# A change to a kernel

A Trainium2 kernel in raw Bass. Each change is traced through the code before it is run; then its result is given, and at the end why.

## The inputs

From the reference program:

~~~python
D_MODEL = 1024
BATCH = 1
SEQ = 256
DEPTH = 1
HEAD_DIM = 64
H_SB = 6
H_MOBA = 5
H_DSA = 5
W_SB = H_SB * HEAD_DIM
W_MOBA = H_MOBA * HEAD_DIM
W_DSA = H_DSA * HEAD_DIM
MOBA_BLOCK = 256
MOBA_TOPK = 3
MOBA_Q_CHUNK = 64
DSA_TOPK_MAX = 256
IDX_HEADS = 8
IDX_DIM = 64
Q_BLOCK = 128
D_FF = -(-8 * D_MODEL // (3 * 256)) * 256
N_BRANCH = 3
D_IN = 3 * W_SB + 3 * W_MOBA + 3 * W_DSA + IDX_HEADS * IDX_DIM + IDX_DIM + IDX_HEADS + N_BRANCH * D_MODEL
RMS_EPS = 1e-6
NEG_BIG = -1e30
ALIBI_HEADS = H_MOBA + H_DSA
kernel_name = "hybrid_sb_moba_dsa_adaln_sandwich"
_drawn_inputs = setup_inputs
def setup_inputs(seed: int = 0) -> dict:
    key = jax.random.key(seed)
    ks = jax.random.split(key, 16)
    nrm = lambda k, shape, s: jax.random.normal(k, shape, jnp.float32) * s
    L, D = DEPTH, D_MODEL
    return {
        "x": nrm(ks[0], (BATCH, SEQ, D), 1.0),
        "c": nrm(ks[1], (BATCH, D), 1.0),
        "w_ada": nrm(ks[2], (L, D, 6 * D), 0.5 * D ** -0.5),
        "b_ada": nrm(ks[3], (L, 6 * D), 0.01),
        "g_pre_mix": 1.0 + nrm(ks[4], (L, D), 0.02),
        "g_post_mix": 1.0 + nrm(ks[5], (L, D), 0.02),
        "w_in": nrm(ks[6], (L, D, D_IN), D ** -0.5),
        "b_gate": nrm(ks[7], (L, N_BRANCH * D), 0.01),
        "w_proj_sb": nrm(ks[8], (L, W_SB, D), W_SB ** -0.5),
        "w_proj_moba": nrm(ks[9], (L, W_MOBA, D), W_MOBA ** -0.5),
        "w_proj_dsa": nrm(ks[10], (L, W_DSA, D), W_DSA ** -0.5),
        "w_o": nrm(ks[11], (L, D, D), D ** -0.5),
        "g_pre_ffn": 1.0 + nrm(ks[12], (L, D), 0.02),
        "g_post_ffn": 1.0 + nrm(ks[13], (L, D), 0.02),
        "w_up": nrm(ks[14], (L, D, 2 * D_FF), D ** -0.5),
        "w_down": nrm(ks[15], (L, D_FF, D), D_FF ** -0.5),
    }
def setup_inputs(seed=0):
    import zlib
    import numpy as np
    out = dict(_drawn_inputs(seed))
    spreads = {}
    factors = {'b_ada': 2.875,
     'g_pre_mix': 2.873,
     'g_post_mix': 8.0,
     'b_gate': 21.505,
     'g_pre_ffn': 22.579,
     'g_post_ffn': 33.176}
    for name, (base, spread) in spreads.items():
        noise = np.random.default_rng([zlib.crc32(name.encode()), seed]).standard_normal(out[name].shape)
        drawn = base * np.exp(spread * noise) if base else spread * noise
        out[name] = __import__('jax').numpy.asarray(drawn.astype(out[name].dtype))
    for name, factor in factors.items():
        out[name] = (out[name] * factor).astype(out[name].dtype)
    return out
~~~

## The kernel

This version passes the check below. Parts that the changes do not touch are left out, as marked.

~~~python
from contextlib import ExitStack
import concourse.bass as bass
from concourse import mybir
F32 = mybir.dt.float32
F32R = mybir.dt.float32r
ALU = mybir.AluOpType
ACT = mybir.ActivationFunctionType
AX_X = mybir.AxisListType.X
P = 128
D = 1024
KC = D // P
S = 256
TT = S // P
HD = 64
# ... lines 15 to 19 left out
SCALE = HD ** -0.5
MASKED = -1e30
TAKEN = -3e38
LOWEST = -3.4e38
SLOPES = [2.0 ** (-8.0 * (i + 1) / (H_MB + H_DS)) for i in range(H_MB + H_DS)]
CAUSAL = 3 * P
BANK = 512
# ... lines 27 to 29 left out
T_QIX, T_KIX, T_QMB, T_KMB, T_QSB, T_KSB, T_QDS, T_KDS = 0, 4, 5, 8, 11, 14, 17, 20
V_MB, V_SB, V_DS = 0, W_MB, W_MB + W_SB
GATE_BLOCKS = 3 * D // BANK
MIX_BLOCKS = [(O_KIX, HD + H_IX), (O_QIX, W_IX), (O_QMB, W_MB - HD), (O_KMB - HD, HD + W_MB), (O_VMB, W_MB),
# ... lines 34 to 37 left out
PROJ_COLS = 256
N_PROJ = D // PROJ_COLS
B_PROJ = N_MIX
B_WO = B_PROJ + N_PROJ
B_FFN = B_WO + 2
FSTEP = 2 * P
N_FFN = FF // FSTEP
FIRST_BLOCK, FIRST_UNIT = 4, 10
# ... lines 46 to 49 left out
    def features(b, tile, cols, base=0):
# ... lines 51 to 73 left out
UNITS = mix_units()
# ... lines 75 to 143 left out
VEC_GATE, VEC_ADA, VEC_PRE_MIX, VEC_POST_MIX, VEC_PRE_FFN, VEC_POST_FFN, VEC_END = (
    0, 3 * KC, 9 * KC, 10 * KC, 11 * KC, 12 * KC, 13 * KC)
SIGMOID_FROM = max(EXP_AT) + 3
# ... lines 147 to 160 left out
def decoder_layer(nc, x, c, w_ada, b_ada, g_pre_mix, g_post_mix, w_in, b_gate, w_proj_sb,
                  w_proj_moba, w_proj_dsa, w_o, g_pre_ffn, g_post_ffn, w_up, w_down, out):
    ctx = ExitStack()
    with ctx:
        def sb(name, shape, dt=F32, scope=ctx):
            return scope.enter_context(nc.sbuf_tensor(name, shape, dt))
        def sem(name):
            return ctx.enter_context(nc.semaphore(name))
        raw = [sb(f"raw{i}", [P, KC * BANK]) for i in range(2)]
        whi = [sb(f"whi{i}", [P, KC * BANK], F32R) for i in range(2)]
        wlo = [sb(f"wlo{i}", [P, KC * BANK], F32R) for i in range(2)]
        xt = sb("xt", [P, TT, D])
        hcut = sb("hcut", [P, KC, 2, S], F32R)
        hhi, hlo = hcut[:, :, 0, :], hcut[:, :, 1, :]
        xn = sb("xn", [P, TT, D])
        hx = xn[:, :, :].rearrange("p t (k n) -> p t k n", n=P)
        ada_part = [xn[:, t, :] for t in range(TT)]
        diag = [xn[:, t, D - P:D] for t in range(TT)]
        gpart, gsum = [xn[:, t, :] for t in range(TT)]
        h32 = xn[:, :, :].rearrange("p t (k n) -> p (t k) n", n=S)
        ident = sb("ident", [P, P])
        ccol = sb("ccol", [P, KC])
# ... lines 183 to 188 stand in the diff
        var, root_, rinv = (sb(name, [P, 8]) for name in ("var", "root", "rinv"))
        warm = sb("warm", [P, 1])
        grow = [None, sb("grow1", [KC, P])]
        ones = sb("ones", [P, P], F32R)
        qscale = sb("qscale", [P, 6])
        mix = ExitStack()
        v = sb("v", [P, TT, D], scope=mix)
# ... lines 196 to 199 left out
        acc = sb("acc", [P, 2 * D], scope=mix)
        mrow = sb("mrow", [P, BANK], scope=mix)
# ... lines 202 to 207 left out
        vecs = sb("vecs", [P, VEC_END], scope=mix)
        score = sb("score", [P, CAUSAL], scope=mix)
        work = sb("work", [P, CAUSAL], scope=mix)
        wixt = work[0:HD + H_IX, 0:S]
        top8 = sb("top8", [P, TT, 8], scope=mix)
        bufa = [sb(f"bufa{i}", [P, CAUSAL], scope=mix) for i in range(2)]
# ... lines 214 to 219 stand in the diff
        gp = [[b[:, 0:S] for b in bufs] for bufs in ((bufa[0], bufa[1], bufp[0]), (bufp[1], buft[0], buft[1]))]
        mix.close()
        early = ExitStack()
        sb("early_pad", [P, (TT + 3 * KC // 4 + N_OCH // 4) * D + (N_OCH % 4 + FULL_OCH) * S], scope=early)
        wo_early = sb("wo_early", [P, 2, D], F32R, scope=early)
        early.close()
        start = ExitStack()
        ada = sb("ada", [P, KC, 2, BANK], scope=start)
# ... lines 228 to 230 left out
        gb = [None] + [sb(f"gb{g}", [P, D], scope=ffn) for g in (1, 2)]
        draw = [sb(f"draw{i}", [P, 2, D], scope=ffn) for i in range(2)]
        dhi = [sb(f"dhi{i}", [P, 2, D], F32R, scope=ffn) for i in range(2)]
        dlo = [sb(f"dlo{i}", [P, 2, D], F32R, scope=ffn) for i in range(2)]
# ... lines 235 to 237 left out
        flo = [sb(f"flo{i}", [P, 2, S], F32R, scope=ffn) for i in range(2)]
        ffn.close()
        psum = ctx.enter_context(nc.psum_tensor("psum", [P, 8, BANK], F32))
        bank = [psum[:, i, :] for i in range(8)]
        B_UNIT, B_Z, B_T, B_O, B_ADA = 0, 2, 4, 6, 7
# ... lines 243 to 249 stand in the diff
        x_raw_turned, root_ready, root_turned, rootrow_ready = (sem("x_raw_turned"), sem("root_ready"), sem("root_turned"),
                                                                sem("rootrow_ready"))
        row_kept, mod_turned, tmp_ready, chunk_hi, chunk_lo, chunk_done = (
            sem("row_kept"), sem("mod_turned"), sem("tmp_ready"), sem("chunk_hi"), sem("chunk_lo"), sem("chunk_done"))
        wo_in = [sem(f"wo_in{k}") for k in range(KC)]
# ... lines 255 to 260 left out
        w_hi, w_lo = sem("w_hi"), sem("w_lo")
        units = sem("units")
        unit_read = sem("unit_read")
        gemv = sem("gemv")
# ... lines 265 to 268 left out
        act_step, dve_step = sem("act_step"), sem("dve_step")
# ... lines 270 to 277 left out
        vec_in, vec_turned, vec_ready = sem("vec_in"), sem("vec_turned"), sem("vec_ready")
# ... lines 279 to 282 left out
        ln_ready, sp_ready, sp_masked, sums, a_ready, a_masked = (sem("ln_ready"), sem("sp_ready"), sem("sp_masked"),
                                                                 sem("sums"), sem("a_ready"), sem("a_masked"))
# ... lines 285 to 294 left out
        ada_dram = w_ada.rearrange("l (p k) n -> p (l k) n", k=KC)
# ... lines 296 to 309 left out
        def first_place(u):
            return bank[u // 2][:, S * (u % 2):S * (u % 2 + 1)]
        def mod_columns(half):
            return bank[6 + half][:, 0:KC].rearrange("p (c a) -> p a c", a=2)
        def block_view(buf, b):
# ... lines 315 to 319 left out
            if b < B_FFN:
                return buf[:, :].rearrange("p (k n) -> p k n", n=D)
            return buf[:, :].rearrange("p (k n) -> p k n", n=BANK)
        def block_parts(b):
            every = slice(None)
            if b == 1:
                return [(P, every, slice(P * q, P * (q + 1))) for q in range(4)]
            if b < N_MIX or b >= B_FFN:
                return [(P, slice(2 * q, 2 * q + 2), every) for q in range(4)]
            if b < B_WO:
                return [(P, slice(0, 3), every), (P, slice(3, 5), every), (P, slice(5, FULL_OCH), every),
                        (P, slice(FULL_OCH, N_OCH), every)]
            return [(P, slice(q, q + 1), every) for q in range(4)]
        gain_dram = nc.dram_tensor("gains", (3, D), F32).ap()
        GAIN_COLUMNS = [None, slice(0, KC), slice(KC, 2 * KC)]
# ... lines 335 to 337 left out
            return block_view(whi[(B_WO + half) % 2], B_WO)[:, kk, :]
        def hold(b):
            return BLOCK_DONE[b - 2] if b >= 2 else 0
        @block.sync
        def _(sp):
# ... lines 343 to 355 stand in the diff
                    sp.wait_ge(w_lo, 2 * (k - 2))
                view = chunk_view(raw, None, k)
                sp.dma_start(view[:, 0:Q_COLS], in_dram[:, k, O_QIX:O_QIX + Q_COLS]).then_inc(chunk_in[k], 16)
                heads = in_dram[:, k, O_QMB:O_QMB + 2 * W_MB].rearrange("p (a n) -> p a n", a=2)
                pairs, last = view[:, Q_COLS:CHUNK_COLS - P], view[:, CHUNK_COLS - P:CHUNK_COLS]
                sp.dma_start(pairs.rearrange("p (a n) -> p a n", a=2), heads[:, :, 0:W_MB - HD]).then_inc(chunk_in[k], 16)
                sp.dma_start(last.rearrange("p (a n) -> p a n", a=2), heads[:, :, W_MB - HD:W_MB]).then_inc(chunk_in[k], 16)
            def load(b):
                dst, arrived = raw[b % 2], raw_in[b % 2]
                if b < FIRST_BLOCK + 2:
                    sp.wait_ge(w_hi, (6, 2 * KC)[b - FIRST_BLOCK])
                    sp.wait_ge(w_lo, (6, 2 * KC)[b - FIRST_BLOCK])
                else:
                    sp.wait_ge(w_hi, 4 * (b - 1))
                    sp.wait_ge(w_lo, 4 * (b - 1))
                if b < N_MIX:
                    c0, n = MIX_BLOCKS[b]
                    if b in KEY_BLOCKS:
                        view = block_view(dst, b)
                        sp.dma_start(view[:, :, 0:n - HD], in_dram[:, :, c0 + HD:c0 + n]).then_inc(arrived, 16)
                        sp.dma_start(view[:, :, n - HD:n], in_dram[:, :, c0:c0 + HD]).then_inc(arrived, 16)
                    else:
                        sp.dma_start(block_view(dst, b), in_dram[:, :, c0:c0 + n]).then_inc(arrived, 16)
                elif b < B_WO:
                    c0 = PROJ_COLS * (b - B_PROJ)
                    view = block_view(dst, b)
                    cols = slice(c0, c0 + PROJ_COLS)
                    for w, k0, n, last in ((w_proj_sb, 0, 3, None), (w_proj_moba, 3, 2, 7), (w_proj_dsa, 5, 2, 8)):
                        sp.dma_start(view[:, k0:k0 + n, :],
                                     w[0, 0:n * P, cols].rearrange("(k p) n -> p k n", p=P)).then_inc(arrived, 16)
                        if last is not None:
                            for p0 in (0, HD):
                                sp.dma_start(view[p0:p0 + HD, last, :], w[0, n * P:n * P + HD, cols]).then_inc(arrived, 16)
                else:
# ... lines 390 to 398 stand in the diff
            def load_step(i, slot, first, third=False):
                view = block_view(raw[slot], B_FFN).rearrange("p k (a n) -> p k a n", a=2)
                if first:
                    sp.wait_ge(w_hi, 4 * (B_WO + 1 + i))
                    sp.wait_ge(w_lo, 4 * (B_WO + 1 + i))
                elif third:
                    sp.wait_ge(up_done, 4)
                else:
                    sp.wait_ge(up_hi, 4 * (i - 2))
                    sp.wait_ge(up_lo, 4 * (i - 2))
                for a in range(2):
                    sp.dma_start(view[:, :, a, :], up_dram[:, :, bass.ds(i * FSTEP + FF * a, FSTEP)]).then_inc(raw_in[slot], 16)
                if first:
                    sp.wait_ge(units, BLOCK_DONE[B_WO - 1])
                    sp.wait_ge(merged, KC)
                else:
                    sp.wait_ge(d_hi, i - 1)
                    sp.wait_ge(d_lo, i - 1)
                sp.dma_start(draw[slot][:, :, :], down_dram[:, bass.ds(2 * i, 2), :]).then_inc(down_in[slot], 16)
# ... lines 418 to 420 left out
            with sp.Fori(3, N_FFN - 1, 2) as i:
                load_step(i, 0, False)
                load_step(i + 1, 1, False)
            for t in range(TT):
                for n in range(2):
                    cols = slice(BANK * n, BANK * (n + 1))
                    sp.wait_ge(x_new, 4 + 2 * t + n + 1)
                    sp.dma_start(out_dram[:, t, cols], xt[:, t, cols]).then_inc(stored, 16)
            sp.wait_ge(stored, 16 * 2 * TT)
        @block.gpsimd
        def _(pool):
            pool.memset(ident[:, :], 0.0).then_inc(consts, 1)
            pool.wait_ge(consts, 1)
            pool.affine_select(out=ident[:, :], in_=ident[:, :], compare_op=ALU.not_equal, fill=1.0,
                               base=0, pattern=[[-1, P]], channel_multiplier=1).then_inc(ident_ready, 1)
            pool.memset(tri[:, :], -1.0).then_inc(consts, 1)
            pool.memset(neg1[:, :], -1.0).then_inc(consts, 1)
            pool.iota(bufa[0][:, 0:P].bitcast(mybir.dt.int32), pattern=[[1, P]], base=0, channel_multiplier=-1).then_inc(consts, 1)
            pool.iota(bufa[0][:, P:CAUSAL].bitcast(mybir.dt.int32), pattern=[[1, 2 * P]], base=-P, channel_multiplier=-1).then_inc(consts, 1)
            pool.wait_ge(consts, 5)
            pool.affine_select(out=tri[:, :], in_=tri[:, :], compare_op=ALU.is_ge, fill=0.0,
                               base=0, pattern=[[-1, P]], channel_multiplier=1).then_inc(consts, 1)
            pool.tensor_copy(dist[:, :], bufa[0][:, :].bitcast(mybir.dt.int32)).then_inc(consts, 1)
            pool.wait_ge(consts, 7)
            for c0 in (0, 2 * P):
                pool.affine_select(out=dist[:, c0:c0 + P], in_=dist[:, c0:c0 + P], compare_op=ALU.is_ge, fill=MASKED,
                                   base=0, pattern=[[-1, P]], channel_multiplier=1).then_inc(consts, 1)
            def load_part(n):
# ... lines 449 to 453 left out
                c0 = D * (2 * g + a)
# ... lines 455 to 463 left out
            for u in range(FIRST_UNIT, N_UNITS):
                if u == max(LOGIT_PAIR_AT):
                    pool.wait_ge(score_added, TT * H_IX)
                    for c0 in (0, 2 * P):
                        pool.affine_select(out=score[:, c0:c0 + P], in_=score[:, c0:c0 + P], compare_op=ALU.is_ge, fill=MASKED,
                                           base=0, pattern=[[-1, P]], channel_multiplier=1).then_inc(score_masked, 1)
                if u in SECOND_AT and SECOND_AT[u] in SB_NO:
# ... lines 471 to 473 left out
                    for c0 in (0, 2 * P):
                        pool.affine_select(out=buft[n % 2][:, c0:c0 + P], in_=buft[n % 2][:, c0:c0 + P], compare_op=ALU.is_gt, fill=0.0,
                                           base=0, pattern=[[1, P]], channel_multiplier=-1).then_inc(a_masked, 1)
# ... lines 477 to 514 left out
        def _(act):
            steps = [0]
            def then(ins):
                steps[0] += 1
                ins.then_inc(act_step, 1)
                act.wait_ge(act_step, steps[0])
            def cut_hi(b, q):
# ... lines 522 to 527 left out
                p, chunks, cols = block_parts(b)[q]
# ... lines 529 to 544 left out
            def modulate(t):
                act.wait_ge(x_turned, 2 * t + 1)
                act.wait_ge(col_ready, 3)
                for c in range(4):
                    ins = act.activation(hx[:, t, c, :], bank[B_TURNED[t]][:, P * c:P * (c + 1)], ACT.Identity,
                                         bias=col[1][:, 8 + c:9 + c], scale=col[2][:, c:c + 1])
                ins.then_inc(h_act, 1)
            def cut_h(t):
                tokens = slice(P * t, P * (t + 1))
                for half, ready in enumerate((h_act, h_dve)):
                    act.wait_ge(ready, t + 1)
                    act.activation(hhi[:, 4 * half:4 * half + 4, tokens], hx[:, t, 4 * half:4 * half + 4, :],
                                   ACT.Copy).then_inc(h_hi, 1)
            def keep_gain(g):
                act.wait_ge(gain_turned, g)
                act.activation(grow[g][:, :], bank[B_ADA][0:KC, 0:P], ACT.Copy).then_inc(grow_ready, 1)
            def take_unit(u):
                b, what, c0, n, dest = UNITS[u]
                src = first_place(u) if u < FIRST_UNIT else bank[B_UNIT + u % 2]
                act.wait_ge(units, 2 * (u // 2) + 2 if u < FIRST_UNIT else u + 1)
                if what == "index keys and weights":
                    act.activation(qk[0:HD, dest, :], src[0:HD, 0:S], ACT.Copy)
                    act.activation(qk[HD:2 * HD, dest, :], src[0:HD, 0:S], ACT.Copy)
                    ins = act.activation(wixt[HD:n, :], src[HD:n, 0:S], ACT.Copy)
                elif what == "features":
                    scale = SCALE if T_QSB <= dest < T_KSB else 1.0
                    if T_QMB <= dest < T_KMB:
                        scale = qscale[0:n, dest - T_QMB:dest - T_QMB + 1]
                    elif T_QDS <= dest < T_KDS:
                        scale = qscale[0:n, 3 + dest - T_QDS:4 + dest - T_QDS]
                    ins = act.activation(qk[0:n, dest, :], src[0:n, 0:S], ACT.Copy, scale=scale)
                elif what == "last head":
                    for part in range(2):
                        scale = {T_QMB + 2: SCALE / SLOPES[8], T_QDS + 2: SCALE / SLOPES[9]}.get(dest[part], 1.0)
                        ins = act.activation(qk[0:HD, dest[part], :], src[HD * part:HD * (part + 1), 0:S], ACT.Copy, scale=scale)
                elif what == "values":
                    ins = act.activation(v[:, dest[0], dest[1]:dest[1] + n], src[:, 0:n], ACT.Copy)
                else:
                    if u == FIRST_GATE:
                        act.wait_ge(vec_ready, 1)
                    ins = act.activation(gates[:, dest, :], src[:, 0:S], ACT.Sigmoid if u >= SIGMOID_FROM else ACT.Identity,
                                         bias=vecs[:, VEC_GATE + dest:VEC_GATE + dest + 1])
                ins.then_inc(unit_read, 1)
            for w, k0 in ((b_ada, VEC_ADA), (g_pre_mix, VEC_PRE_MIX), (b_gate, VEC_GATE),
# ... lines 589 to 593 left out
            act.activation(csil[:, :], ccol[:, :], ACT.Silu).then_inc(c_ready, 1)
            act.wait_ge(c_ready, 1)
            load_roots()
            act.wait_ge(x_in[0], 16)
            act.activation(squares0[0], xt[:, 0, :], ACT.Square, accum_out=ssq[:, 0, 0:1]).then_inc(ss_ready, 2)
            for i in (0, 2):
                act.wait_ge(x_raw_turned, i + 1)
# ... lines 601 to 617 stand in the diff
                    act.wait_ge(consts, 3)
                    act.activation(ones[:, :], neg1[:, :], ACT.Copy, scale=-1.0).then_inc(ones_set, 1)
                if k == 1:
                    act.preload_act_table_set("natural_log_exp_and_others")
            for q in range(4):
                cut_hi(FIRST_BLOCK, q)
            for u in range(FIRST_UNIT):
                take_unit(u)
            for u in range(FIRST_UNIT, N_UNITS):
                for b, q in PIECES_AT.get(u, []):
                    cut_hi(b, q)
                if u in EXP_AT and EXP_AT[u] in SB_NO:
# ... lines 630 to 637 left out
                    then(act.activation(e, z, ACT.Abs))
                    then(act.activation(e, e, ACT.Exp, scale=-1.0))
# ... lines 640 to 647 left out
                if u in EXP_AT and EXP_AT[u] in SOFT_NO:
# ... lines 649 to 651 left out
                    if n >= 2:
                        if n - 2 in SB_NO:
                            act.wait_ge(sums, SB_NO[n - 2] + 1)
                        else:
                            act.wait_ge(p_turned, SOFT_NO[n - 2] + 1)
                    for t, (c0, c1) in enumerate(((0, P), (P, CAUSAL))):
                        ins = act.activation(bufp[n % 2][:, c0:c1], bufa[n % 2][:, c0:c1], ACT.Exp,
                                             scale=SLOPES[2 * h + (branch == "ds")],
                                             bias=smax[:, n % 2, t:t + 1], accum_out=ssum[:, n % 2, t:t + 1])
                    ins.then_inc(exp_ready, 1)
                if u in OUTPUT_AT:
# ... lines 663 to 665 left out
                    act.activation(ohi[0:parts, ch, :], bank[B_O][0:parts, 0:S], ACT.Copy).then_inc(o_hi, len(heads))
# ... lines 667 to 775 left out
        def _(dve):
            steps = [0]
            def then(ins):
                steps[0] += 1
                ins.then_inc(dve_step, 1)
                dve.wait_ge(dve_step, steps[0])
            def cut_lo(b, q):
                dve.wait_ge(w_hi, 4 * b + q + 1)
                p, chunks, cols = block_parts(b)[q]
# ... lines 785 to 807 left out
            def spread_root(j, t):
                dve.tensor_scalar(diag[t], ident[:, :], rinv[:, j:j + 1], None, ALU.mult).then_inc(xn_ready, 1)
            def modulate(t):
                dve.wait_ge(x_turned, 2 * t + 2)
                for c in range(4, 8):
                    ins = dve.tensor_scalar(hx[:, t, c, :], bank[B_TURNED[t] + 1][:, P * (c - 4):P * (c - 3)], col[2][:, c:c + 1],
                                            col[1][:, 8 + c:9 + c], ALU.mult, ALU.add)
                ins.then_inc(h_dve, 1)
            def cut_h(t):
                tokens = slice(P * t, P * (t + 1))
                for half in range(2):
                    dve.wait_ge(h_hi, 2 * t + half + 1)
                    dve.tensor_tensor(hlo[:, 4 * half:4 * half + 4, tokens], hx[:, t, 4 * half:4 * half + 4, :],
                                      hhi[:, 4 * half:4 * half + 4, tokens].bitcast(F32), ALU.subtract).then_inc(h_lo, 1)
            def columns(g):
# ... lines 823 to 826 left out
                then(dve.tensor_tensor(m.rearrange("p (j c) -> p j c", j=4), vecs[:, bias:bias + 2 * KC].rearrange("p (j c) -> p j c", j=4),
                                       turned_sums, ALU.subtract))
                if g == 1:
                    ins = dve.tensor_tensor(first, first, vecs[:, VEC_POST_MIX:VEC_POST_MIX + KC], ALU.mult)
                else:
                    ins = dve.scalar_tensor_tensor(first, first, 1.0, vecs[:, VEC_PRE_FFN:VEC_PRE_FFN + KC], ALU.add, ALU.mult)
                then(ins)
                dve.sem_inc(col_ready, 1)
            def accumulate(n):
                g, k, a = ADA_PARTS[n]
                sums, part = acc[:, D * a:D * (a + 1)], ada_part[n % 2]
# ... lines 838 to 840 left out
                elif n:
                    dve.wait_ge(acc_done, n)
                if k == 0:
                    ins = dve.tensor_scalar(sums, part, csil[:, 0:1], None, ALU.mult)
                else:
                    ins = dve.scalar_tensor_tensor(sums, part, csil[:, k:k + 1], sums, ALU.mult, ALU.add)
                ins.then_inc(acc_done, 1)
            def rows(g):
                dve.wait_ge(summed, g)
                dve.tensor_copy(mrow[:, :], bank[B_ADA][:, :]).then_inc(m_ready, 1)
            for i, (h, ds) in enumerate((h, ds) for ds in (0, 1) for h in (0, 2, 4)):
# ... lines 852 to 857 stand in the diff
            dve.tensor_reduce(pick[:, :], ident[:, :].rearrange("p (b a r) -> p a b r", a=2, r=32)[:, :, :, 0], AX_X, ALU.add).then_inc(pick_ready, 1)
            dve.wait_ge(x_in[1], 16)
            dve.tensor_tensor_reduce(squares0[1], xt[:, 1, :], xt[:, 1, :], 1.0, 0.0, ALU.mult, ALU.add,
                                     ssq[:, 0, 1:2]).then_inc(ss_ready, 2)
            for i in (1, 3):
                dve.wait_ge(x_raw_turned, i + 1)
                dve.tensor_copy(h32[:, 2 * i:2 * i + 2, :], turned_two(i)).then_inc(x_kept_dve, 1)
            dve.wait_ge(vec_turned, 1)
            then(dve.tensor_copy(vecs[:, :], bank[4][:, 0:VEC_END]))
            dve.wait_ge(ss_ready, 4)
            then(dve.tensor_scalar(var[:, 0:TT], ssq[:, 0, :], 1.0 / D, EPS, ALU.mult, ALU.add))
            dve.sem_inc(var_ready, 2)
            then(dve.tensor_scalar(vecs[:, VEC_ADA + KC:VEC_ADA + 2 * KC], vecs[:, VEC_ADA + KC:VEC_ADA + 2 * KC], 1.0, None, ALU.add))
            dve.sem_inc(vec_ready, 1)
            dve.wait_ge(sqrt_ready, 2)
            v2, r2, t2 = var[:, 0:TT], rinv[:, 0:TT], root_[:, 0:TT]
            then(dve.reciprocal(r2, t2))
            then(dve.tensor_tensor(t2, v2, r2, ALU.mult))
            then(dve.tensor_tensor(t2, t2, r2, ALU.mult))
            then(dve.tensor_scalar(t2, t2, -0.5, 1.5, ALU.mult, ALU.add))
            dve.tensor_tensor(r2, r2, t2, ALU.mult).then_inc(root_ready, 1)
            dve.wait_ge(root_turned, 1)
            dve.tensor_copy(rootrow, bank[3][:, S:2 * S]).then_inc(rootrow_ready, 1)
            def chunk_cut_lo(k):
# ... lines 882 to 894 stand in the diff
                if k % 4 < 2:
                    dve.wait_ge(x_kept_act, k // 4 + 1)
                else:
                    dve.wait_ge(x_kept_dve, k // 4 + 1)
                if k >= 2:
                    dve.wait_ge(chunk_hi, k - 1)
                dve.scalar_tensor_tensor(htmp[k % 2], h32[:, k, :], col[0][:, KC + k:KC + k + 1], rootrow,
                                         ALU.mult, ALU.mult).then_inc(tmp_ready, 1)
            def chunk_rest(k):
                dve.wait_ge(chunk_hi, k + 1)
                dve.scalar_tensor_tensor(hlo[:, k, :], htmp[k % 2], col[0][:, k:k + 1], hhi[:, k, :].bitcast(F32),
                                         ALU.add, ALU.subtract).then_inc(chunk_lo, 1)
# ... lines 907 to 918 stand in the diff
            def reach(n):
                return dsel if HEADS[n][0] == "ds" else dist
            for u in range(FIRST_UNIT, N_UNITS):
                for b, q in PIECES_AT.get(u, []):
                    cut_lo(b, q)
                if u == FIRST_UNIT:
                    dve.wait_ge(wix_turned, 1)
                    then(dve.tensor_copy(wix[:, :, :], bank[B_ADA][:, 0:TT * H_IX].rearrange("p (t h) -> p t h", t=TT)))
                    dve.sem_inc(wix_ready, 1)
                if u in LOGIT_PAIR_AT:
                    for h in (2 * LOGIT_PAIR_AT[u], 2 * LOGIT_PAIR_AT[u] + 1):
# ... lines 930 to 932 left out
                        for t, (c0, c1) in enumerate(((0, P), (P, CAUSAL))):
                            w = wix[:, t, h:h + 1]
                            if h == 0:
                                ins = dve.tensor_scalar(score[:, c0:c1], bufp[0][:, c0:c1], w, 0.0, ALU.mult, ALU.add)
                            else:
                                ins = dve.scalar_tensor_tensor(score[:, c0:c1], bufp[h % 2][:, c0:c1], w, score[:, c0:c1],
                                                               ALU.mult, ALU.add)
                            ins.then_inc(score_added, 1)
# ... lines 941 to 947 left out
                if u in NORM_AT and NORM_AT[u] in SOFT_NO:
# ... lines 949 to 952 left out
                    for t, (c0, c1) in enumerate(((0, P), (P, CAUSAL))):
                        ins = dve.tensor_scalar(bufp[n % 2][:, c0:c1], bufp[n % 2][:, c0:c1], ssum[:, n % 2, t:t + 1], None, ALU.mult)
                    ins.then_inc(p_ready, 1)
                if u in EXP_AT and EXP_AT[u] in SB_NO:
# ... lines 957 to 960 left out
                    if n >= 2:
                        if n - 2 in SB_NO:
                            dve.wait_ge(sums, SB_NO[n - 2] + 1)
                        else:
                            dve.wait_ge(p_turned, SOFT_NO[n - 2] + 1)
                    dve.scalar_tensor_tensor(bufp[n % 2][:, :], z, 0.0, bufa[n % 2][:, :], ALU.max, ALU.add).then_inc(sp_ready, 1)
                if u in SCORES_AT and SCORES_AT[u] in SOFT_NO:
# ... lines 968 to 975 left out
                    for t, (c0, c1) in enumerate(((0, P), (P, CAUSAL))):
                        ins = dve.tensor_tensor_reduce(bufa[n % 2][:, c0:c1], z[:, c0:c1], reach(n)[:, c0:c1], 1.0, LOWEST,
# ... lines 978 to 980 left out
                if u in ROUND_AT:
# ... lines 982 to 986 left out
                    for t, c0, c1 in halves:
                        ins = dve.max(top8[:, t, :], src[:, c0:c1])
                    then(ins)
                    for t, c0, c1 in halves:
                        ins = dve.match_replace(work[:, c0:c1], top8[:, t, :], src[:, c0:c1], TAKEN)
# ... lines 992 to 1060 left out
            def f_tile(i, slot, j, whole=False):
# ... lines 1062 to 1069 left out
                dve.tensor_tensor(fsil[slot][:, j, :], usum[:, j, :], fsil[slot][:, j, :], ALU.mult).then_inc(f_ready, 1)
# ... lines 1071 to 1073 left out
            def gate_part_sum(i):
# ... lines 1075 to 1077 left out
                dve.scalar_tensor_tensor(gsum, gpart, csil_all[:, bass.ds(i - 1, 1)], gsum, ALU.mult, ALU.add).then_inc(gate_done, 1)
# ... lines 1079 to 1105 left out
            dve.tensor_tensor(wlo[0][:, 0:D], gsum, whi[0][:, 0:D].bitcast(F32), ALU.subtract).then_inc(gate_lo, 1)
# ... lines 1107 to 1109 left out
            for n in range(2):
                cols = slice(BANK * n, BANK * (n + 1))
                then(dve.tensor_tensor(gb[2][:, cols], gb[2][:, cols], bank[B_UP[0][n]][:, :], ALU.mult))
            for t in range(TT):
                add_residual(1, t)
        @block.tensor
        def _(pe):
            def three(dst, a, b, first, last):
# ... lines 1118 to 1148 stand in the diff
                        pe.wait_ge(x_in[t], 16)
# ... lines 1150 to 1163 stand in the diff
                    pe.wait_ge(wix_ready, 1)
                else:
                    pe.wait_ge(grow_ready, 1)
                for j in range(PART_COLS[g] // BANK):
                    mm = pe.matmul(bank[B_ADA][32 * j:32 * j + 32, :], neg1[:, 0:32], acc[:, BANK * j:BANK * (j + 1)],
                                   start=True, stop=True, tile_position=(0, 32 * j))
                mm.then_inc(summed, 1)
            def turn_rows(g):
                pe.wait_ge(m_ready, g)
                for n in range(4):
                    mm = pe.transpose(bank[B_ADA][:, P * n:P * (n + 1)], mrow[:, P * n:P * (n + 1)], ident[:, :])
                mm.then_inc(m_turned, 1)
            def turn_gain(g):
                pe.wait_ge(col_ready, g + 1)
                pe.transpose(bank[B_ADA][0:KC, 0:P], col[g][:, GAIN_COLUMNS[g]], ident[:, :]).then_inc(gain_turned, 1)
            def turn_x(t):
                pe.wait_ge(xn_ready, t + 1)
                for half in range(2):
                    for c in range(4 * half, 4 * half + 4):
                        dst = bank[B_TURNED[t] + half][:, P * (c % 4):P * (c % 4 + 1)]
                        mm = pe.matmul(dst, xt[:, t, P * c:P * (c + 1)], diag[t], start=True, stop=True)
                    mm.then_inc(x_turned, 1)
            def unit(u):
                b, what, c0, n, dest = UNITS[u]
                if u < FIRST_UNIT + 2:
                    pe.wait_ge(unit_read, 2 * (u - FIRST_UNIT + 1))
# ... lines 1190 to 1192 left out
                for k in range(KC):
                    if k % 2 == 0 and UNITS[u - 1][0] != b:
                        pe.wait_ge(w_hi, 4 * b + k // 2 + 1)
                        pe.wait_ge(w_lo, 4 * b + k // 2 + 1)
# ... lines 1197 to 1204 left out
            def query_major(heads, done):
                for dst, q, k, p0 in heads:
                    pe.matmul(dst[:, 0:P], q[p0:p0 + HD, 0:P], k[p0:p0 + HD, 0:P], start=True, stop=True)
                for dst, q, k, p0 in heads:
                    pe.matmul(dst[:, P:CAUSAL], q[p0:p0 + HD, P:S], k[p0:p0 + HD, :], start=True, stop=True).then_inc(done, 1)
            def key_major(heads, done):
                for dst, q, k, p0 in heads:
                    pe.matmul(dst[:, 0:S], k[p0:p0 + HD, 0:P], q[p0:p0 + HD, :], start=True, stop=False, skip_group_check=True)
                for dst, q, k, p0 in heads:
                    pe.matmul(dst[:, S:CAUSAL], k[p0:p0 + HD, P:S], q[p0:p0 + HD, P:S], start=False, stop=True,
                              skip_group_check=True).then_inc(done, 1)
# ... lines 1216 to 1231 left out
            def second(n):
                if n in SB_NO:
# ... lines 1234 to 1237 left out
                    pe.matmul(z[:, P:S], neg1[:, :], s[:, S:CAUSAL], start=False, stop=True, skip_group_check=True).then_inc(sums, 1)
                else:
# ... lines 1240 to 1246 left out
                    for c in range(3):
                        mm = pe.transpose(bank[B_T][:, P * c:P * (c + 1)], bufp[n % 2][:, P * c:P * (c + 1)], ident[:, :])
                    mm.then_inc(p_turned, 1)
            def output(heads):
# ... lines 1251 to 1257 left out
                for keys in range(2):
                    for n in heads:
                        h, v0 = HEADS[n][1], HEADS[n][4]
                        p0, a = HD * (h % 2), buft[n % 2]
                        dst, cols = bank[B_O][p0:p0 + HD, :], slice(v0 + HD * h, v0 + HD * (h + 1))
                        if keys == 0:
                            pe.matmul(dst[:, 0:S], v[:, 0, cols], a[:, 0:S], start=True, stop=False, skip_group_check=True)
                        else:
                            pe.matmul(dst[:, P:S], v[:, 1, cols], a[:, S:CAUSAL], start=False, stop=True,
                                      skip_group_check=True).then_inc(o_ready, 1)
            pe.wait_ge(ident_ready, 1)
            for i in range(4):
                turn_raw_x(i)
# ... lines 1271 to 1309 stand in the diff
                    pe.wait_ge(col_ready, 1)
                    for t in range(TT):
                        mm = pe.transpose(bank[B_ADA][:, H_IX * t:H_IX * (t + 1)], wixt[HD:HD + H_IX, P * t:P * (t + 1)],
                                          ident[HD:HD + H_IX, HD:HD + H_IX])
                    mm.then_inc(wix_turned, 1)
# ... lines 1315 to 1336 left out
            for f in range(KC):
                b = B_PROJ + f // 2
                if f % 2 == 0:
                    pe.wait_ge(w_hi, 4 * (b + 1))
                    pe.wait_ge(w_lo, 4 * (b + 1))
# ... lines 1342 to 1351 left out
                for i, branch in enumerate(("sb", "mb", "ds")):
                    dst = bank[2 * i + 1 - f % 2][:, 0:S]
# ... lines 1354 to 1360 left out
            def out_part(t, half, n, kk):
                b, k, cols = B_WO + half, 4 * half + kk, slice(BANK * n, BANK * (n + 1))
# ... lines 1363 to 1493 left out
~~~

## The check

Each version is built for the chip and then run in the instruction-level simulator with its race detector on. The run must end, and the outputs must be finite and agree with the reference within bounds. A version can fail by a data race, a semaphore race, a deadlock, NaN or inf, wrong values, a read of memory that it has not written, or a refusal by the build. The simulator fills memory that was never written with NaN and refuses most reads of bytes that still belong to an earlier tile. The race detector takes semaphore waits and drains, with what follows from them, as order. Queue order serves between TensorE's matmuls and transposes, except in the row-tile case below; on another engine it does not order a compute instruction's write after an earlier compute instruction's read, whatever the distance. It also counts as data races, when nothing orders them, two engines on one PSUM bank and 32-partition quadrant, reads included; two matmuls from different row tiles of one tiling mode into one bank and quadrant; and two Pool instructions in which different Q7 cores both read or both write the same 16 partitions, the cores being counted from each operand's start partition. A wait on an engine's compute instruction covers its earlier compute instructions. Most reads of SBUF or PSUM bytes last written under another tensor's name are refused, padding included.

## Change 1, to the kernel above

~~~diff
--- before.py
+++ after.py
@@ -183,6 +183,7 @@
         csil_all = sb("csil", [P, KC + 1])
         csil = csil_all[:, 0:KC]
         pick = sb("pick", [P, 2])
+        one = sb("one", [P, 1])
         crep = sb("crep", [P, KC, 32])
         col = [sb(f"col{g}", [P, 16]) for g in range(3)]
         ssq = sb("ssq", [P, 8, 2])
@@ -214,6 +215,7 @@
         bufp = [sb(f"bufp{i}", [P, CAUSAL], scope=mix) for i in range(2)]
         buft = [sb(f"buft{i}", [P, CAUSAL], scope=mix) for i in range(2)]
         squares0 = [acc[:, D * t:D * (t + 1)] for t in range(TT)]
+        late_sums = acc[:, D:2 * D]
         htmp, rootrow = [b[:, 0:S] for b in bufp], buft[0][:, 0:S]
         smax = sb("smax", [P, 2, TT], scope=mix)
         ssum = sb("ssum", [P, 2, TT], scope=mix)
@@ -243,7 +245,8 @@
         B_Y = ((6, 0), (4, 6))
         B_TURNED = (2, 4)
         B_UP = ((2, 3), (0, 1))
-        ada_in = [sem(f"ada_in{p}") for p in range(KC)]
+        ada_in = [sem(f"ada_in{p}") for p in range(KC // 2)]
+        late_in, late_summed, one_set, mod_first = [sem(f"late_in{k}") for k in range(KC)], sem("late_summed"), sem("one_set"), sem("mod_first")
         chunk_in = [sem(f"chunk_in{k}") for k in range(KC)]
         ident_ready, pick_ready = sem("ident_ready"), sem("pick_ready")
         x_kept_act, x_kept_dve = sem("x_kept_act"), sem("x_kept_dve")
@@ -343,13 +346,13 @@
             sp.dma_start(ccol[:, :], c.rearrange("b (p k) -> p (b k)", k=KC)).then_inc(c_in, 16)
             for t in range(TT):
                 sp.dma_start(xt[:, t, :], x_dram[:, t, :]).then_inc(x_in[t], 16)
-            def load_ada(half):
+            def load_ada():
                 for p in range(KC // 2):
-                    if half:
-                        sp.wait_ge(gemv, p + 1)
                     for a in range(2):
-                        cols = slice(D * a + BANK * half, D * a + BANK * (half + 1))
-                        sp.dma_start(ada[:, 2 * p:2 * p + 2, a, :], ada_dram[:, 2 * p:2 * p + 2, cols]).then_inc(ada_in[4 * half + p], 16)
+                        sp.dma_start(ada[:, 2 * p:2 * p + 2, a, :], ada_dram[:, 2 * p:2 * p + 2, D * a:D * a + BANK]).then_inc(ada_in[p], 16)
+            def load_late(k):
+                sp.wait_ge(gemv, k // 2 + 1)
+                sp.dma_start(ada[:, k, :, :], ada_dram[:, k, 0:2 * D].rearrange("p (a n) -> p a n", a=2)[:, :, BANK:D]).then_inc(late_in[k], 16)
             def load_chunk(k):
                 if k >= 6:
                     sp.wait_ge(w_hi, 2 * (k - 2))
@@ -390,9 +393,11 @@
                     k0 = 4 * (b - B_WO)
                     for kk in range(4):
                         sp.dma_start(block_view(dst, b)[:, kk, :], wo_dram[:, k0 + kk, :]).then_inc(wo_in[k0 + kk], 16)
+            load_ada()
             for k in range(KC):
-                if k % 4 == 0:
-                    load_ada(k // 4)
+                if k == KC // 2:
+                    for i in range(KC):
+                        load_late(i)
                 load_chunk(k)
             for b in range(FIRST_BLOCK, B_FFN):
                 load(b)
@@ -601,17 +606,11 @@
                 act.activation(h32[:, 2 * i:2 * i + 2, :], turned_two(i), ACT.Copy).then_inc(x_kept_act, 1)
             act.wait_ge(var_ready, 2)
             act.activation(root_[:, 0:TT], var[:, 0:TT], ACT.Sqrt).then_inc(sqrt_ready, 2)
-            def keep_row(half):
-                act.wait_ge(gemv, 4 * half + 4)
-                if half:
-                    act.wait_ge(mod_turned, half)
-                act.activation(mrow[:, :], bank[5][:, :], ACT.Copy).then_inc(row_kept, 1)
-            keep_row(0)
+            act.wait_ge(gemv, KC // 2)
+            act.activation(mrow[:, :], bank[5][:, :], ACT.Copy).then_inc(row_kept, 1)
             for k in range(KC):
                 act.wait_ge(chunk_in[k], 48)
                 act.activation(chunk_view(whi, end_hi, k), chunk_view(raw, None, k), ACT.Copy).then_inc(w_hi, 2)
-                if k == 4:
-                    keep_row(1)
                 act.wait_ge(tmp_ready, k + 1)
                 act.activation(hhi[:, k, :], htmp[k % 2], ACT.Identity, bias=col[0][:, k:k + 1]).then_inc(chunk_hi, 1)
                 if k == 2:
@@ -852,6 +851,7 @@
                 for odd in range(2 if h < 4 else 1):
                     ins = dve.memset(qscale[HD * odd:HD * (odd + 1), i:i + 1], SCALE / SLOPES[2 * (h + odd) + ds])
             ins.then_inc(qscale_set, 1)
+            dve.memset(one[:, :], 1.0).then_inc(one_set, 1)
             dve.wait_ge(c_ready, 1)
             dve.tensor_copy(crep[:, :, :], csil[:, :, None].to_broadcast([P, KC, 32])).then_inc(c_ready, 1)
             dve.wait_ge(ident_ready, 1)
@@ -882,13 +882,21 @@
                 dve.wait_ge(w_hi, 2 * (k + 1))
                 dve.tensor_tensor(chunk_view(wlo, end_lo, k), chunk_view(raw, None, k),
                                   chunk_view(whi, end_hi, k).bitcast(F32), ALU.subtract).then_inc(w_lo, 2)
-            def half_columns(half):
-                dve.wait_ge(mod_turned, half + 1)
-                c0, sums = 4 * half, mod_columns(half)
-                scale, base = col[0][:, KC + c0:KC + c0 + 4], VEC_ADA + KC + c0
-                then(dve.tensor_tensor(scale, sums[:, 1, :], vecs[:, base:base + 4], ALU.add))
-                then(dve.tensor_tensor(scale, scale, vecs[:, VEC_PRE_MIX + c0:VEC_PRE_MIX + c0 + 4], ALU.mult))
-                then(dve.tensor_tensor(col[0][:, c0:c0 + 4], sums[:, 0, :], vecs[:, VEC_ADA + c0:VEC_ADA + c0 + 4], ALU.add))
+            def chunk_columns(c0, c1):
+                n, sums = c1 - c0, mod_columns(c0 // 4)[:, :, c0 % 4:c0 % 4 + c1 - c0]
+                scale, base = col[0][:, KC + c0:KC + c1], VEC_ADA + KC + c0
+                then(dve.tensor_tensor(scale, sums[:, 1, :], vecs[:, base:base + n], ALU.add))
+                then(dve.tensor_tensor(scale, scale, vecs[:, VEC_PRE_MIX + c0:VEC_PRE_MIX + c1], ALU.mult))
+                then(dve.tensor_tensor(col[0][:, c0:c1], sums[:, 0, :], vecs[:, VEC_ADA + c0:VEC_ADA + c1], ALU.add))
+            def late_sum(k):
+                dve.wait_ge(late_in[k], 16)
+                part = ada[:, k, :, :].rearrange("p a n -> p (a n)")
+                if k == 0:
+                    ins = dve.tensor_scalar(late_sums, part, csil[:, 0:1], None, ALU.mult)
+                else:
+                    dve.wait_ge(late_summed, k)
+                    ins = dve.scalar_tensor_tensor(late_sums, part, csil[:, k:k + 1], late_sums, ALU.mult, ALU.add)
+                ins.then_inc(late_summed, 1)
             def chunk_scaled(k):
                 if k == 0:
                     dve.wait_ge(rootrow_ready, 1)
@@ -907,12 +915,21 @@
             for k in range(KC):
                 if k:
                     chunk_cut_lo(k)
-                if k % 4 == 0:
-                    half_columns(k // 4)
+                if k == 0:
+                    dve.wait_ge(mod_first, 1)
+                    chunk_columns(0, 1)
+                elif k == KC // 2:
+                    dve.wait_ge(mod_turned, 2)
+                    chunk_columns(4, 8)
                 chunk_scaled(k)
                 if k == 0:
                     chunk_cut_lo(k)
                 chunk_rest(k)
+                if k == 0:
+                    dve.wait_ge(mod_turned, 1)
+                    chunk_columns(1, 4)
+                for i in {2: (0, 1), 3: range(2, KC)}.get(k, ()):
+                    late_sum(i)
             dve.sem_inc(col_ready, 1)
             for q in range(4):
                 cut_lo(FIRST_BLOCK, q)
@@ -1118,31 +1135,37 @@
                 pe.matmul(dst, a[0], b[0], start=first, stop=False)
                 pe.matmul(dst, a[0], b[1], start=False, stop=False)
                 return pe.matmul(dst, a[1], b[0], start=False, stop=last)
-            def row_products(half, p):
-                pe.wait_ge(ada_in[4 * half + p], 32)
-                if half == 0 and p == 0:
+            def row_products(p):
+                pe.wait_ge(ada_in[p], 32)
+                if p == 0:
                     pe.wait_ge(c_ready, 2)
-                elif p == 0:
-                    pe.wait_ge(row_kept, half)
                 for odd in range(2):
                     for a in range(2):
                         p0 = 64 * odd + 32 * a
                         mm = pe.matmul(bank[5][p0:p0 + 32, :], crep[:, 2 * p + odd, :], ada[:, 2 * p + odd, a, :],
                                        start=p == 0, stop=p == KC // 2 - 1, tile_position=(0, p0))
                 mm.then_inc(gemv, 1)
-            def turn_row(half):
-                pe.wait_ge(row_kept, half + 1)
-                if half == 0:
-                    pe.wait_ge(pick_ready, 1)
-                    pe.wait_ge(x_kept_act, 1)
-                    pe.wait_ge(x_kept_dve, 1)
+            def turn_row():
+                pe.wait_ge(row_kept, 1)
+                pe.wait_ge(pick_ready, 1)
+                pe.wait_ge(x_kept_act, 1)
                 for c in range(4):
-                    mm = pe.matmul(bank[6 + half][:, 2 * c:2 * c + 2], mrow[:, P * c:P * (c + 1)], pick[:, :], start=True, stop=True)
+                    mm = pe.matmul(bank[6][:, 2 * c:2 * c + 2], mrow[:, P * c:P * (c + 1)], pick[:, :], start=True, stop=True)
+                    if c == 0:
+                        mm.then_inc(mod_first, 1)
                 mm.then_inc(mod_turned, 1)
-            PRODUCTS_AT = {(1, 4): 0, (1, 9): 1, (2, 4): 2, (2, 9): 3}
-            def warm_up(n):
+            def turn_late_sums():
+                pe.wait_ge(late_summed, KC)
+                pe.wait_ge(one_set, 1)
+                pe.wait_ge(x_kept_dve, 1)
+                for c in range(4):
+                    for a in range(2):
+                        cols = slice(BANK * a + P * c, BANK * a + P * (c + 1))
+                        mm = pe.matmul(bank[7][:, 2 * c + a:2 * c + a + 1], late_sums[:, cols], one[:, :], start=True, stop=True)
+                mm.then_inc(mod_turned, 1)
+            def warm_up(n, place=2):
                 for _ in range(n):
-                    pe.transpose(bank[2][:, 0:P], ident[:, :], ident[:, :])
+                    pe.transpose(bank[place][:, 0:P], ident[:, :], ident[:, :])
             def turn_raw_x(i):
                 for t in range(TT):
                     if i == 0:
@@ -1150,14 +1173,16 @@
                     for c in (2 * i, 2 * i + 1):
                         mm = pe.transpose(turned(c)[:, P * t:P * (t + 1)], xt[:, t, P * c:P * (c + 1)], ident[:, :])
                 mm.then_inc(x_raw_turned, 1)
-            def first_unit(u, k):
+            def first_unit(u, k, passes=(0, 1, 2)):
                 b, what, c0, n, dest = UNITS[u]
                 base = CHUNK_COLS - P if what == "last head" else CHUNK_BASE[b] + c0
                 wh, wl = [chunk_view(x, ends, k)[:, base:base + n] for x, ends in ((whi, end_hi), (wlo, end_lo))]
-                dst = first_place(u)[0:n, :]
-                pe.matmul(dst, wh, hhi[:, k, :], start=k == 0 and u in (1, 2, 4, 6, 8), stop=False, skip_group_check=True)
-                pe.matmul(dst, wh, hlo[:, k, :], start=False, stop=False, skip_group_check=True)
-                return pe.matmul(dst, wl, hhi[:, k, :], start=False, stop=k == KC - 1, skip_group_check=True)
+                products = ((wh, hhi), (wh, hlo), (wl, hhi))
+                for i in passes:
+                    w, h = products[i]
+                    mm = pe.matmul(first_place(u)[0:n, :], w, h[:, k, :], start=k == 0 and i == 0 and u in (1, 2, 4, 6, 8),
+                                   stop=k == KC - 1 and i == 2, skip_group_check=True)
+                return mm
             def sum_acc(g):
                 pe.wait_ge(acc_done, PARTS_UNTIL[g])
                 if g == 1:
@@ -1271,39 +1296,50 @@
             pe.wait_ge(vec_in, 16 * 6)
             pe.transpose(bank[4][:, 0:VEC_END], vec_rows[:, :], ident[0:VEC_END, 0:VEC_END]).then_inc(vec_turned, 1)
             for p in range(KC // 2):
-                row_products(0, p)
+                row_products(p)
                 if p < KC // 2 - 1:
                     warm_up(8)
             pe.wait_ge(root_ready, 1)
             for t in range(TT):
                 mm = pe.transpose(bank[3][:, S + P * t:S + P * (t + 1)], rinv[:, t:t + 1].to_broadcast([P, P]), ident[:, :])
             mm.then_inc(root_turned, 1)
-            turn_row(0)
-            warm_up(16)
-            for k in range(KC):
+            turn_row()
+            warm_up(4)
+            first_order = [1, 0] + list(range(2, FIRST_UNIT))
+            pe.wait_ge(w_hi, 2)
+            pe.wait_ge(chunk_hi, 1)
+            for u in first_order:
+                if u == 1:
+                    pe.wait_ge(x_kept_act, 2)
+                elif u == 2:
+                    pe.wait_ge(x_kept_dve, 2)
+                elif u == 6:
+                    pe.wait_ge(rootrow_ready, 1)
+                elif u == 8:
+                    pe.wait_ge(vec_ready, 1)
+                first_unit(u, 0, (0,))
+            pe.wait_ge(w_lo, 2)
+            for u in first_order:
+                first_unit(u, 0, (2,))
+            pe.wait_ge(chunk_lo, 1)
+            for u in first_order:
+                mm = first_unit(u, 0, (1,))
+            mm.then_inc(chunk_done, 1)
+            for k in range(1, KC):
                 pe.wait_ge(w_hi, 2 * (k + 1))
                 pe.wait_ge(w_lo, 2 * (k + 1))
                 pe.wait_ge(chunk_hi, k + 1)
                 pe.wait_ge(chunk_lo, k + 1)
-                for n in range(FIRST_UNIT):
-                    u = n ^ 1 if k == 0 and n < 2 else n
-                    if k == 0 and n == 0:
-                        pe.wait_ge(x_kept_act, 2)
-                    if k == 0 and u == 2:
-                        pe.wait_ge(x_kept_dve, 2)
-                    if k == 0 and u == 6:
-                        pe.wait_ge(rootrow_ready, 1)
-                    if k == 0 and u == 8:
-                        pe.wait_ge(vec_ready, 1)
+                for u in range(FIRST_UNIT):
                     mm = first_unit(u, k)
                     if k == KC - 1:
                         mm.then_inc(units, 1)
-                    elif n == FIRST_UNIT - 1:
+                    elif u == FIRST_UNIT - 1:
                         mm.then_inc(chunk_done, 1)
-                    if (k, n) in PRODUCTS_AT:
-                        row_products(1, PRODUCTS_AT[k, n])
-                    if (k, n) == (3, 1):
-                        turn_row(1)
+                if k == KC // 2 - 1:
+                    warm_up(6, 5)
+                    turn_late_sums()
+                    warm_up(8, 5)
             for u in range(FIRST_UNIT, N_UNITS):
                 unit(u)
                 if u == FIRST_UNIT:
~~~

### Trace

1. The diff, hunk by hunk.
 - `one`, [P, 1] F32 in SBUF, is added.
 - `late_sums = acc[:, D:2 * D]`, the bytes of `squares0[1]`, is named.
 - `ada_in` shrinks to 4 semaphores; `late_in` (8), `late_summed`, `one_set` and `mod_first` are added.
 - Sync: `load_ada` loads only the first column half; `load_late(k)` loads the second half of row group k into `ada[:, k]`, all eight before chunk 4.
 - ScalarE: a single copy of bank 5 to `mrow` remains; the second is gone.
 - VectorE: `one` is set; `half_columns` becomes `chunk_columns(c0, c1)`, called for (0,1), (1,4), (4,8); `late_sum` is added at k = 2 and 3.
 - TensorE: `row_products` and `turn_row` lose their half; `mod_first` is raised in the middle of `turn_row`; `turn_late_sums` writes bank 7; `warm_up` takes a bank; `first_unit` takes a pass list; the k = 0 products are split into three sweeps.

2. Loads. `load_late(k)` does `sp.wait_ge(gemv, k // 2 + 1)`. `row_products(p)` reads `ada[:, 2p:2p+2]` and increments `gemv` on its last matmul. For k = 0 the wait is 1, for k = 3 it is 2, for k = 7 it is 4, and the maximum is 4. Each overwrite therefore follows the matmuls that read those bytes, and those matmuls waited `ada_in[p]` at 32, which is two DMAs of 16. The source `ada_dram[:, k, 0:2D]`, split as (a n) and cut to `BANK:D`, is [P, 2, 512], the destination's shape. `late_in[k]` has one DMA and is awaited at 16. This closes.

3. Late sums. Does the first write into `late_sums` meet the squares of `xt[:, 1, :]`? VectorE wrote them in `tensor_tensor_reduce(squares0[1], ...)` with `ss_ready` += 2, and later executed `dve.wait_ge(ss_ready, 4)`. That orders the overwrite. Trip k = 0 writes all 1024 columns, k = 1 waits `late_summed` 1, and k = 7 waits 7. `csil` was awaited through `c_ready`. Element a*512 + n of `part` matches the slice `BANK * a + P * c` used by `turn_late_sums`.

4. `turn_late_sums`. The stationary operand is `late_sums` [128, 128] and the moving operand is `one` [128, 1], both F32, giving a [128, 1] output in column 2c + a of bank 7. `mod_columns(1)` reads `bank[7][:, 0:KC]` as (c a), so the columns agree. `one_set` covers the constant. The wait `late_summed` 8 is met after `late_sum(7)` at VectorE's k = 3; that trip needs `chunk_hi` from ScalarE, which needs loads, `tmp_ready` and, at k = 2, `consts` 3 from Pool's memsets. TensorE's wait after its k = 3 products makes no cycle. VectorE's k = 4 then waits `mod_turned` 2. The later `accumulate` writes to `acc` come after that wait in VectorE's order, so the late reads are covered.

5. The removed `x_kept_dve` wait in `turn_row`. Could bank 6 still be under a copy into `h32`? The definition of `turned_two` is left out. TensorE has already executed `pe.wait_ge(root_ready, 1)`. VectorE raised that after both its `h32` copies, and after `sqrt_ready`, which ScalarE raised after its two copies. All four copies are covered whatever the mapping.

6. `turn_row` and its early signal. The lines are:
 `mm = pe.matmul(bank[6][:, 2 * c:2 * c + 2], ...)`,
 `if c == 0: mm.then_inc(mod_first, 1)`,
 and after the loop `mm.then_inc(mod_turned, 1)`.
 For c = 0, columns 0:2 of bank 6 are written and `mod_first` becomes 1. For c = 1, 2 and 3, columns 2:4, 4:6 and 6:8 of the same bank are written on all 128 partitions, with no wait between them.
 On VectorE at k = 0: `dve.wait_ge(mod_first, 1)` then `chunk_columns(0, 1)`. There `sums = mod_columns(0)[:, :, 0:1]`, and `mod_columns(0)` is `bank[6][:, 0:KC]`. Its first and third instructions read bank 6 at columns 1 and 0, over 128 partitions.
 Does anything order those reads with the matmuls for c = 1 to 3? `mod_first` covers only the c = 0 matmul and earlier ones. `mod_turned` is awaited only after `chunk_rest(0)`. In the other direction, the three matmuls wait on nothing from these reads. They are unordered.
 The bytes are disjoint, but the Trainium skill's PSUM page says that a TensorE write and a VectorE read in one bank and 32-partition quadrant at once collide even at disjoint columns, and that the guard must go by bank and quadrant. The check counts that pair as a data race. The old code read bank 6 only after `mod_turned`, the signal of the last matmul. This suspicion does not close.

7. The split k = 0 sweep. Sweep 0 needs `wh` and `hhi`: `w_hi` 2 and `chunk_hi` 1 are awaited. Sweep 2 needs `wl`: `w_lo` 2. Sweep 1 needs `hlo`: `chunk_lo` 1. With order 1, 0, 2, ..., 9, `start` falls only at pass 0 of u = 1, 2, 4, 6, 8, each the first matmul into banks 0 to 4; no later start clears those bits. At k = 7 the default pass order ends with i = 2, which carries `stop`. The per-bank waits for `x_kept_act`, `x_kept_dve`, `rootrow_ready` and `vec_ready` stand before the first write of each bank.

8. `warm_up(6, 5)` and `warm_up(8, 5)` write bank 5. ScalarE's only printed read at this stage is the `mrow` copy, and TensorE awaited `row_kept` 1 in `turn_row`. Clean.

9. Columns of `col[0]`. At k = 0, `chunk_columns(0, 1)` fills columns 0 and 8, which `chunk_scaled(0)`, the bias of `hhi[:, 0, :]` and `chunk_rest(0)` use. Columns 1 to 3 and 9 to 11 follow after `mod_turned` 1, before k = 1; columns 4 to 7 and 12 to 15 come at k = 4 before use. The values are right in arithmetic.

10. Weighing. Loads, late sums, bank 7, the split products and the semaphore counts all hold, and no deadlock appears. The one fault is in step 6: VectorE's reads of bank 6 against the second to fourth matmuls of `turn_row`. No semaphore orders them, so it holds on every schedule for a detector that goes by waits, and it sits early in the program. The forecast is a data race, a PSUM bank conflict on bank 6.

Verdict before the run: it fails with a data race (chance of passing: 5 in 100).

### Result

The version failed with a data race.

~~~text
PsumBankConflict: PSUM bank conflict (core 0): DVE READ(psum) and the earlier PE WRITE(psum) both use PSUM bank 6, partitions 0-31, and nothing orders them: the earlier instruction is PE instruction #63 and engine DVE is only synchronized with PE instructions through #60.
Prior Instruction I-2216 :  PE Matmult out=[dt.float32@psum_set+3078:[[4096, 128], [1, 2]]] in=[dt.float32@pick_set:[[2, 128], [1, 2]], dt.float32@mrow_set+384:[[512, 128], [1, 128]]] start_tensor_calc=True stop_tensor_calc=True tile_size=(128, 128) tile_position=(0, 0)  update:S[mod_turned]++1
Current Instruction I-1189 : DVE TensorTensor wait:S[mod_first]>=1 out=[dt.float32@col0_set+8:[[16, 128], [1, 1]]] in=[dt.float32@psum_set+3073:[[4096, 128], [2, 1]], dt.float32@vecs_set+32:[[104, 128], [1, 1]]] op=AluOpType.add  update:S[dve_step]++1
~~~

## Trying a fix

Step 6 found this fault. The Current Instruction, I-1189, is the first add of `chunk_columns(0, 1)`, released by `mod_first`. The Prior Instruction, I-2216, PE #63, is the c = 3 matmul raising `mod_turned`. DVE is synchronized only through PE #60, the c = 0 matmul.

~~~diff
--- before.py
+++ after.py
@@ -884,5 +884,5 @@
                                   chunk_view(whi, end_hi, k).bitcast(F32), ALU.subtract).then_inc(w_lo, 2)
             def chunk_columns(c0, c1):
-                n, sums = c1 - c0, mod_columns(c0 // 4)[:, :, c0 % 4:c0 % 4 + c1 - c0]
+                n, sums = c1 - c0, mod_columns(1 if c0 in (0, 4) else 0)[:, :, c0 % 4:c0 % 4 + c1 - c0]
                 scale, base = col[0][:, KC + c0:KC + c1], VEC_ADA + KC + c0
                 then(dve.tensor_tensor(scale, sums[:, 1, :], vecs[:, base:base + n], ALU.add))
@@ -1150,6 +1150,7 @@
                 pe.wait_ge(pick_ready, 1)
                 pe.wait_ge(x_kept_act, 1)
+                pe.wait_ge(x_kept_dve, 1)
                 for c in range(4):
-                    mm = pe.matmul(bank[6][:, 2 * c:2 * c + 2], mrow[:, P * c:P * (c + 1)], pick[:, :], start=True, stop=True)
+                    mm = pe.matmul(bank[6 if c else 7][:, 2 * c:2 * c + 2], mrow[:, P * c:P * (c + 1)], pick[:, :], start=True, stop=True)
                     if c == 0:
                         mm.then_inc(mod_first, 1)
~~~

The c = 0 product goes to bank 7 and VectorE reads it there, while the matmuls for c = 1 to 3 write bank 6, read only after `mod_turned`. The early signal survives. The new risk is bank 7 itself: `x_kept_dve` and `root_ready` cover the earlier copies, and `late_summed` at 8 puts `turn_late_sums` after VectorE's read. No count changes. A fault in a left-out line, hidden by the first, remains possible. Chance of passing: 87 in 100.

The patched version passed the check.

The run confirms the patched version under the check; it was not run on a chip. The patch cures the fault: VectorE's early reads and the three remaining matmuls now use different banks. It keeps the early signal; only the wait for `x_kept_dve` that the change had taken out of `turn_row` comes back. The added `pe.wait_ge(x_kept_dve, 1)` was not tested alone and is already met once `root_ready` has been awaited; the same wait in `turn_late_sums` is now redundant. Holding back the matmuls for c = 1 to 3 would also mend it, at the cost of overlap.

## Why change 1 failed

The rule is that PSUM accesses by two engines must be guarded by bank and 32-partition quadrant, not by address, as the Trainium skill's PSUM page states; a signal on one matmul says nothing of the later ones. Before the change VectorE read bank 6 only after `mod_turned`, raised by the last matmul into it. A chip would be harmed if the two overlap: that page measured `PSUM_COLLISION` and wrong read data even at disjoint columns.

The trace in hindsight. Step 6 decided it, with the right pair of accesses, the right bank and the right rule. Step 5 argued that `root_ready` already covers the copies out of the turned banks, with `turned_two` left out; the patched version waits for `x_kept_dve` in `turn_row`, where bank 7 is now first written for these products, so its pass does not test that argument. Steps 4 and 7, on the late sums and the split k = 0 products, fit the pass of the patched version, which keeps both.

To carry over. When a signal is moved from the last to an earlier matmul of a group so that a reader may start sooner, check whether the remaining matmuls write the reader's PSUM bank and quadrant, even at other columns.
